# A change to a kernel

A Trainium2 kernel in raw Bass. Each change is traced through the code before it is run; then its result is given, and at the end why.

## The inputs

From the reference program:

~~~python
D_MODEL = 1024
BATCH = 1
SEQ = 512
DEPTH = 2
DEC_BATCH = 8
DEC_SEQ = 16
PAST_LEN = 256
CHUNK = 64
HEAD_DIM = 64
N_MLSTM_HEADS = 4
N_ATT_HEADS = 8
N_POOL_GROUPS = 4
POOL_GROUP_DIM = 64
POOL_WINDOWS = (2, 4, 8, 16)
POOL_HIST = 15
D_MLSTM = N_MLSTM_HEADS * HEAD_DIM
D_ATT = N_ATT_HEADS * HEAD_DIM
D_POOL = N_POOL_GROUPS * POOL_GROUP_DIM
D_MIX = D_MLSTM + D_ATT + D_POOL
N_IDX_HEADS = 4
D_IDX = 64
TOPK_MAX = 256
IDX_QBLK = 32
N_BUCKETS = 32
MAX_DISTANCE = 128
D_FF = 2816
N_EXPERTS = 8
TOP_K = 2
D_FF_EXPERT = 1408
N_DENSE = (DEPTH + 1) // 2
N_MOE = DEPTH // 2
D_IN = 4 * D_MLSTM + 2 * N_MLSTM_HEADS + 3 * D_ATT + N_IDX_HEADS * D_IDX + D_IDX + N_IDX_HEADS + D_POOL
FORGET_BIAS = 3.0
EPS = 1e-6
kernel_name = 'hybrid_streaming_mlstm_dsa_pool_step'
_drawn_inputs = setup_inputs
def setup_inputs(seed: int = 0) -> dict:
    key = jax.random.key(seed)
    keys = list(jax.random.split(key, 40))
    counter = [0]
    def nrm(shape, scale=1.0):
        k = keys[counter[0]]
        counter[0] += 1
        return jax.random.normal(k, shape, jnp.float32) * scale
    D = D_MODEL
    inputs = {
        'x_prompt': nrm((BATCH, SEQ, D)),
        'x_sample': nrm((DEC_BATCH, DEC_SEQ, D)),
        'c_prompt': nrm((BATCH, D)),
        'c_sample': nrm((DEC_BATCH, D)),
        'cache_k': nrm((DEPTH, DEC_BATCH, PAST_LEN, N_ATT_HEADS, HEAD_DIM)),
        'cache_v': nrm((DEPTH, DEC_BATCH, PAST_LEN, N_ATT_HEADS, HEAD_DIM)),
        'cache_kidx': nrm((DEPTH, DEC_BATCH, PAST_LEN, D_IDX)),
        'state_C': nrm((DEPTH, DEC_BATCH, N_MLSTM_HEADS, HEAD_DIM, HEAD_DIM), 0.5),
        'state_n': nrm((DEPTH, DEC_BATCH, N_MLSTM_HEADS, HEAD_DIM)),
        'state_m': nrm((DEPTH, DEC_BATCH, N_MLSTM_HEADS)),
        'state_pool': nrm((DEPTH, DEC_BATCH, POOL_HIST, D_POOL)),
        'rel_bias': nrm((N_BUCKETS, N_ATT_HEADS), 0.5),
        'norm_g': 1.0 + nrm((DEPTH, 2, D), 0.02),
        'w_ada': nrm((DEPTH, D, 6 * D), 0.5 * D ** -0.5),
        'b_ada': nrm((DEPTH, 6 * D), 0.02),
        'w_in': nrm((DEPTH, D, D_IN), D ** -0.5),
        'b_gates': jnp.concatenate([nrm((DEPTH, N_MLSTM_HEADS), 0.1),
                                    FORGET_BIAS + nrm((DEPTH, N_MLSTM_HEADS), 0.1)], axis=-1),
        'w_pool': nrm((DEPTH, N_POOL_GROUPS, POOL_GROUP_DIM, POOL_GROUP_DIM), POOL_GROUP_DIM ** -0.5),
        'pool_scale': 1.0 + nrm((DEPTH, D_POOL), 0.02),
        'w_out': nrm((DEPTH, D_MIX, D), D_MIX ** -0.5),
        'w1': nrm((N_DENSE, D, D_FF), D ** -0.5),
        'w3': nrm((N_DENSE, D, D_FF), D ** -0.5),
        'w2': nrm((N_DENSE, D_FF, D), D_FF ** -0.5),
        'w_router': nrm((N_MOE, D, N_EXPERTS), D ** -0.5),
        'b_router': nrm((N_MOE, N_EXPERTS), 0.01),
        'we1': nrm((N_MOE, N_EXPERTS, D, D_FF_EXPERT), D ** -0.5),
        'we3': nrm((N_MOE, N_EXPERTS, D, D_FF_EXPERT), D ** -0.5),
        'we2': nrm((N_MOE, N_EXPERTS, D_FF_EXPERT, D), D_FF_EXPERT ** -0.5),
        'final_g': 1.0 + nrm((D,), 0.02),
    }
    return inputs
def setup_inputs(seed=0):
    import zlib
    import numpy as np
    out = dict(_drawn_inputs(seed))
    spreads = {}
    factors = {'pool_scale': 4.941, 'b_router': 5.067, 'final_g': 2.933}
    for name, (base, spread) in spreads.items():
        noise = np.random.default_rng([zlib.crc32(name.encode()), seed]).standard_normal(out[name].shape)
        drawn = base * np.exp(spread * noise) if base else spread * noise
        out[name] = __import__('jax').numpy.asarray(drawn.astype(out[name].dtype))
    for name, factor in factors.items():
        out[name] = (out[name] * factor).astype(out[name].dtype)
    return out
~~~

## The kernel

This version passes the check below. Parts that the changes do not touch are left out, as marked.

~~~python
import math
from contextlib import ExitStack
import numpy as np
import concourse.bass as bass
from concourse import mybir
P = 128
D = 1024
KD = D // P
TP = 512
NB, TS = 8, 16
T = TP + NB * TS
NT = T // P
NTP = TP // P
DEPTH = 2
# ... lines 15 to 23 left out
FE = 1408
NF = FE // P
NE = 8
RIDERS = 32
PASS = P + RIDERS
# ... lines 29 to 31 left out
MOST_PASSES = MOST_RIDDEN + LEAST_RIDDEN
MAX_PASSES = MOST_PASSES + 1
# ... lines 34 to 66 left out
NPLACE = 9
AHEAD = 4
UP_ROWS, DOWN_ROWS = 2 * KD, NF
# ... lines 70 to 76 left out
LOOK = 5
# ... lines 78 to 127 left out
    def add(self, name, n=1):
# ... lines 129 to 163 left out
def build(nc, a, c, o, d):
# ... lines 165 to 173 left out
    with ctx:
        def sb(name, shape):
            return ctx.enter_context(nc.sbuf_tensor(name, shape, F32))
        def sem(name):
            return ctx.enter_context(nc.semaphore(name))
        def along(ap, axis, n):
            u = ap.unsqueeze(axis)
            s = list(u.shape)
            s[axis] = n
            return u.broadcast_to(s)
        XT = sb("residual_t", [P, KD, T])
        MOD = sb("modulation_t", [P, DEPTH, 6 * KD, 1 + NB])
        VEC = sb("vectors_t", [P, 2 * P])
        ident = sb("ident", [P, P])
# ... lines 188 to 201 left out
        TABLE = ctx.enter_context(nc.sbuf_tensor("token_table", [P, 2, MAX_PASSES], I32))
        PASSES = ctx.enter_context(nc.sbuf_tensor("passes", [1, 32], I32))
# ... lines 204 to 206 left out
        SUM4 = sb("group_sums", [P, 1 + NB])
# ... lines 208 to 251 left out
        _, DENSE_PRODUCT, _, SG = r(NF, HALF), r(NF, HALF), r(2, SLOT), r(2, HALF)
        r = carver(REG)
        _, _, _, PRODUCT, SGM = r(FE), r(6, FE), r(2 * NF, P), r(FE), r(FE)
# ... lines 255 to 259 left out
        _, XR, ACTR, GR_RIDERS, YB_RIDERS = r(2 * KD, P), r(KD, RIDERS), r(3, P), r(D), r(D // 4)
        GATE_ROWS, GATES_SPREAD = h(2, D), h(KD, P)
        h = carver(HTf)
        SHIFT_ROWS, _, SHIFT_SPREAD = h(2, D), h(2, D), h(KD, P)
# ... lines 264 to 274 left out
        CH, DC, DCX = g(2, 12, parts=MH), g(12, parts=MH), g(MH, 12, parts=MH)
        RW = carver(REG)(3, T, parts=MH)
        tail = [carver(WR[:, s, KD * 256:]) for s in range(NSLOT)]
        AR, ML, MT = (tail[s](PADS, parts=MH) for s in range(3))
# ... lines 279 to 282 left out
        MQM, CPR, CTP = g(2, NB, P), g(MH, HD, parts=HD + 1), g(2, HD + 1)
        NMX, DM = g(MH, P, parts=MH), [g(MH, P), tail[3](MH, P)]
# ... lines 285 to 287 left out
        CS = m(NB, MH, HD, parts=HD + 1)
# ... lines 289 to 294 left out
        QM, _, RL = MQM, g(2 * NB * P + 512), g(2, TP)
# ... lines 296 to 307 left out
        KV_PLACES = len(KVS)
# ... lines 309 to 311 left out
        PO = carver(SEL)(2, T)
        WINDOWS = [WR[:, s, KD * 256:KD * 256 + HIST + TP] for s in range(NSLOT)]
        h = carver(HTf)
        PHI, WP = h(2, P, parts=NB * HIST), h(2, HD)
        KOUT, KIO, PUO = h(NT, NH * HD), h(NT, HD), h(2, 2 * P)
        g = carver(TMP)
        NTS, _ = g(P), g(2 * TP)
# ... lines 319 to 323 left out
        SS, SQ, DENSE_NTS, DIAG, NT2 = g(T), g(T), g(P), g(NT, P), g(2, TP)
        ROOTS = DIAG.rearrange("p t j -> p (t j)")
        ROOT, SQUARES, TOKEN_ROOT = (VEC[:, 160 + NT * i:160 + NT * (i + 1)] for i in range(3))
        g = carver(TMP)
# ... lines 328 to 335 stand in the diff
        REACHED, OF_PASS, OF_REST = g(2, NT, MAX_PASSES + 1), g(2, NT, MAX_PASSES), g(2, NT, PASS)
        CNT, OVER, BEYOND = g(NE), g(NE), g(NE)
# ... lines 338 to 344 stand in the diff
        mix_memory.__exit__(None, None, None)
        scratch_memory.__exit__(None, None, None)
        hidden_memory.__exit__(None, None, None)
        lower_memory = nc.sbuf_tensor("hidden_lower_parts", [P, KD, T], F32R)
# ... lines 349 to 353 left out
        _, HI_IN_SCRATCH = z(SCRATCH - 3 * FE), z(3, FE)
        upper_memory = nc.sbuf_tensor("upper_parts", [P, KD, T], F32R)
# ... lines 356 to 365 left out
        _, HI_IN_REGION, ACTH, ACTL = r(FE), r(6, FE), r(NF, P), r(NF, P)
        r = carver(REGR)
        DENSEH, DENSEL, DENSE_WHI = r(NF, HALF), r(NF, HALF), r(2, SLOT)
        r = carver(REGR)
        MIXH, OUT_WHI = r(KD, T), r(2, KD * 256)
# ... lines 371 to 376 left out
        before_ring = 2 * KD * T + SCRATCH
# ... lines 378 to 383 left out
        ctx.enter_context(nc.sbuf_tensor("before_expert_lower", [P, before_ring], F32))
        ERL = ctx.enter_context(nc.sbuf_tensor("expert_lower", [P, NPLACE, FE], F32R))
        ctx.enter_context(nc.sbuf_tensor("after_expert_lower", [P, NSLOT * SLOT + REGION - NPLACE * FE], F32))
        PS = ctx.enter_context(nc.psum_tensor("banks", [P, 8, 512], F32))
        for_act, for_dve = sem("banks_for_act"), sem("banks_for_dve")
# ... lines 389 to 428 left out
        one_hots_ready, table_ready = sem("one_hots_ready"), sem("table_ready")
        masks_ready, slots_ready = sem("masks_ready"), sem("slots_ready")
# ... lines 431 to 456 left out
        before = [1] * ADA_FIRST
# ... lines 458 to 473 left out
        tiles = lambda t: slice(t * P, (t + 1) * P)
# ... lines 475 to 495 left out
        def by_batch(ap):
            return ap.rearrange("p (b t) -> p b t", t=TS)
# ... lines 498 to 500 left out
        def _(sp):
# ... lines 502 to 513 left out
            def cols(w, spans):
                total = sum(s[1] for s in spans)
                def parts(slot):
# ... lines 517 to 567 left out
            sp.wait_ge(slots_ready, 1)
# ... lines 569 to 571 left out
            def expert_rows(e, up):
                nonlocal q
                w1, w3, w2 = (x[bass.ds(e, 1), :, :, :].rearrange("e p k n -> p (e k) n") for x in by_row)
                for src in [(w1, w3)[which][:, k, :] for k, which in UP_ORDER] if up else [w2[:, f, :] for f in range(NF)]:
# ... lines 576 to 580 left out
                    place = q % NPLACE
                    q += 1
                    sp.dma_start(ER[:, place, 0:src.shape[1]], src).then_inc(expert_in[place], 16)
# ... lines 584 to 601 left out
        def _(pool):
# ... lines 603 to 629 left out
            for l in range(DEPTH):
# ... lines 631 to 660 left out
                def load_keys(b):
                    place = b % KV_PLACES
                    load(keys_in[place],
                         (KVS[place][:, 0, :, :], a["cache_k"][l, b, :, :, :].rearrange("(t p) h d -> p t (h d)", p=P)))
                def load_values(b):
                    place = b % KV_PLACES
# ... lines 667 to 697 left out
                if l % 2:
                    pool.wait_ge(router_parts_ready, PLACE_CLEARED)
                    load(router_in,
                         (WRT[:, :, 0:NE], a["w_router"][l // 2, :, :].rearrange("(k p) e -> p k e", p=P)),
                         (BRB[:, :], a["b_router"][l // 2:l // 2 + 1, :].broadcast_to([P, NE])),
                         (BEFORE[:, :], c["before"]), (PNUM[:, :], c["pass_numbers"]), (TOKF[:, :], c["token_ids"]),
                         (SNUM[:, :], c["slot_numbers"]), (PFIRST[:, :], c["pass_firsts"]))
# ... lines 705 to 716 left out
                if l % 2:
# ... lines 718 to 720 left out
                    y_of = d["y_rows"].rearrange("(i p) n -> i p n", p=PASS)
                    def know(columns, at, known):
                        nc.gpsimd.tensor_copy(IDX[:, columns], TABLE[:, columns, at].rearrange("p r i -> p (r i)")).then_inc(tokens_copied, 1)
                        pool.wait_ge(tokens_copied, known)
                        nc.gpsimd.tensor_tensor(NOTE[:, 0:1], ident[:, 0:1], ident[:, 0:1], ALU.add).then_inc(tokens_known, 1)
                    def gather():
                        pool.indirect_dma_start(GR[:, :], None, d["h_rows"],
                                                bass.IndirectOffsetOnAxis(ap=IDX[:, 0:1], axis=0),
                                                bounds_check=T - 1).then_inc(gathered_in, 16)
                    def gather_riders():
                        pool.indirect_dma_start(GR_RIDERS[0:RIDERS, :], None, d["h_rows"],
                                                bass.IndirectOffsetOnAxis(ap=IDX[0:RIDERS, 1:2], axis=0),
                                                bounds_check=T - 1).then_inc(riders_in, 16)
# ... lines 734 to 741 left out
                    pool.wait_ge(table_ready, 1)
                    pool.wait_ge(h_rows_out, 16 * NTP)
                    pool.wait_ge(moe_y_out, 16)
                    know(slice(0, 1), slice(0, 1), 1)
                    gather()
                    pool.wait_ge(table_ready, 2)
                    know(slice(1, 2), slice(0, 1), 2)
                    gather_riders()
                    load(router_in, (FINAL_ROW, a["final_g"].rearrange("(one n) -> one n", one=1).broadcast_to([P, D])))
                    ridden = pool.value_load(PASSES[0:1, RIDDEN_TRIPS_AT:RIDDEN_TRIPS_AT + 1],
                                             min_val=LEAST_RIDDEN - 2, max_val=MOST_RIDDEN - 2)
                    trips = pool.value_load(PASSES[0:1, TRIPS_AT:TRIPS_AT + 1], min_val=LEAST_PASSES - 2, max_val=MOST_PASSES - 2)
                    for first in (1, 2):
# ... lines 755 to 785 left out
                    nc.gpsimd.tensor_tensor(NOTE[:, 0:1], ident[:, 0:1], ident[:, 0:1], ALU.add)
                    after(f"ffn{l}")
                    for t in range(NT):
                        for dst, slot in ((YA, SLOT1), (YC, SLOT2)):
                            pool.indirect_dma_start(
                                dst[:, t, :], None, d["y_rows"],
                                bass.IndirectOffsetOnAxis(ap=slot[:, t:t + 1], axis=0),
                                bounds_check=MAX_PASSES * PASS - 1).then_inc(pair_in[t], 16)
# ... lines 794 to 798 left out
        def _(pe):
            n = Tally()
            holder = [None] * 8
            signals = {"act": (for_act, act_drained), "dve": (for_dve, dve_drained)}
# ... lines 803 to 805 left out
            def take(s, inc=1):
                wait(s, n.add(s.name, inc))
# ... lines 808 to 819 left out
            def mm(out, lhsT, rhs, first, last):
                return nc.tensor.matmul(out, lhsT, rhs, start=first, stop=last)
# ... lines 822 to 948 left out
            for l in range(DEPTH):
# ... lines 950 to 1062 left out
                for t in range(NT):
# ... lines 1064 to 1080 left out
                    for pair in range(2):
                        columns = slice(pair * (HD + 1), (pair + 1) * (HD + 1))
# ... lines 1083 to 1282 left out
                def pool_products(k, columns, out):
                    for half in range(2):
                        at = slice(half * HD, (half + 1) * HD)
                        ins = mm(out[at, :], WP[at, k, :], PO[at, k, columns], True, True)
# ... lines 1287 to 1291 left out
                for k in range(2):
                    ins = tr(PS[:, 6, k * NB * HIST:(k + 1) * NB * HIST], PHI[:, k, :])
# ... lines 1294 to 1303 stand in the diff
                    claim(4 + k)
                    hand(pool_products(k, slice(0, TP), PS[:, 4 + k, :]), "act", 4 + k)
# ... lines 1306 to 1321 left out
                def logit_products(ks):
                    for k in ks:
                        wait(residual_ready, RESIDUALS_BEFORE[f"out{l}"] + k + 1)
                        ins = mm(PS[32 * (k % 4):32 * (k % 4 + 1), 1, :], WRT_GAINED[:, k, :], XT[:, k, 0:TP], k < 4, k >= 4)
# ... lines 1326 to 1341 left out
                else:
# ... lines 1343 to 1345 left out
                    for k in range(KD):
                        ins = mm(PS[32 * (k % 4):32 * (k % 4 + 1), 2, 0:P], WRT[:, k, :], XGS[:, k, :], k < 4, k >= 4)
                    hand(ins, "dve", 2)
                    claim(3)
# ... lines 1350 to 1356 stand in the diff
                    spread_roots()
                if l % 2:
                    for u, b in enumerate((1, 2, 6, 7)):
                        kind, half = divmod(u, 2)
                        claim(b)
                        for j in range(4):
                            k = 4 * half + j
                            columns = SHIFT_SPREAD[:, k, :] if kind else MOD[:, l, 3 * KD + k, 0:1].broadcast_to([P, P])
                            ins = mm(PS[:, b, tiles(j)], columns, ident[:, :], True, True)
                        hand(ins, "act", b)
                    def turn_gained(t):
                        for half in range(2):
                            b = 4 + (2 * t + half) % 4
                            claim(b)
                            for j in range(4):
                                k = 4 * half + j
                                if t < NTP:
                                    ins = mm(PS[:, b, tiles(j)], XT[:, k, tiles(t)], GAIN_DIAGONALS[:, k, :], True, True)
# ... lines 1375 to 1387 stand in the diff
                        claim(b)
                        for j in range(4):
                            ins = tr(PS[:, b, tiles(j)], XT[:, 4 * half + j, tiles(t)])
                        hand(ins, "act", b)
                    for b, rest in enumerate((slice(0, P), slice(P, PASS))):
                        take(one_hots_ready)
                        claim(b)
                        for i in range(2):
                            for t in range(NT):
                                ins = mm(PS[0:rest.stop - rest.start, b, 0:MAX_PASSES], OF_REST[:, i, t, rest], OF_PASS[:, i, t, :],
# ... lines 1398 to 1400 left out
                if l % 2:
# ... lines 1402 to 1407 left out
                    place = 0
# ... lines 1409 to 1412 left out
                    def weight_parts():
                        nonlocal place
                        take(expert_split)
                        at = place % NPLACE
                        place += 1
# ... lines 1418 to 1427 left out
                    def turn_riders(bank):
                        wait(riders_in, riders.add("riders_in", 16))
                        claim(bank)
                        for k in range(KD):
                            ins = mm(PS[:, bank, RIDERS * k:RIDERS * (k + 1)], GR_RIDERS[0:RIDERS, tiles(k)], ident[0:RIDERS, 0:RIDERS], True, True)
# ... lines 1433 to 1453 left out
                    def ride(row, up_row=None, down_row=None):
                        at = row % NPLACE
                        landed = 16 * (row // NPLACE + 1)
                        wait(expert_in[at], landed if riders.i is None else riders.i * (16 * PASS_ROWS // NPLACE) + landed)
                        if down_row is None:
                            k, which = UP_ORDER[up_row]
                            b, width, starts, first, last = 3 + 4 * which, RIDER_COLS, RIDER_AT, k == 0, k == KD - 1
                            stationary = [XR[:, k, :]] * 4
                            if up_row == 0:
                                wait(riders_ready, riders.value("riders_ready"))
                        else:
                            b, width, starts, first, last = 2, D // 4, range(0, D, D // 4), down_row == 0, down_row == NF - 1
                            group, j = RIDER_BLOCK[down_row]
                            stationary = [ACTR[:, j, RIDERS * group:RIDERS * (group + 1)]] * 4
                            if down_row == 0:
                                wait(rider_product_ready, riders.value("rider_product_ready"))
                        if first:
                            claim(b)
                        for g in range(4):
                            ins = mm(PS[RIDERS * g:RIDERS * (g + 1), b, 0:width], stationary[g],
                                     ER[:, at, starts[g]:starts[g] + width], first, last)
                        ins.then_inc(rows_ridden, 1)
                        if last:
                            made = {2: rider_y_ready, 3: rider_silu_made, 7: rider_product_made}[b]
                            holder[b] = (made, riders.add(made.name))
                    def up(ridden, following):
                        wait(rows_split, n.value("rows_split"))
                        for c in range(UP_ROWS):
                            k, which = UP_ORDER[c]
                            w = weight_parts()
                            for part in PART_ORDER:
# ... lines 1485 to 1491 left out
                                if k == KD - 1:
                                    ins.then_inc((gates_summed, ups_summed)[which], 1)
# ... lines 1494 to 1503 stand in the diff
                        banks = (0, 1) if ridden else (3, 7)
                        for f in range(NF):
# ... lines 1506 to 1508 left out
                            for half, b in enumerate(banks):
                                if f == 0:
                                    claim(b)
                                begin, ins = product(PS[:, b, :], [x[:, f, :] for x in (ACTH, ACTL)],
                                                     [x[:, half * 512:(half + 1) * 512] for x in w], f == 0, f == NF - 1)
                                free_place(begin)
                                if f == NF - 1:
# ... lines 1516 to 1525 stand in the diff
                                turn_riders(3)
                            if products and f in (4, 8):
# ... lines 1528 to 1532 left out
                    for u, unit in enumerate(LATE_ROWS):
                        b = u % 6
                        claim(b)
                        for j in range(4):
                            if unit[0] == "gates":
# ... lines 1538 to 1540 left out
                                columns = MOD[:, l, 5 * KD + k, 0:1].broadcast_to([P, P]) if unit[1] == 0 else GATES_SPREAD[:, k, :]
                                ins = mm(PS[:, b, tiles(j)], columns, ident[:, :], True, True)
                            else:
                                ins = tr(PS[:, b, tiles(j)], XT[:, 4 * unit[1] + j, tiles(unit[0])])
                        holder[b] = hand(ins, KEPT_BY[u], b)
                    n.add("moe_y_ready", 2)
# ... lines 1547 to 1558 stand in the diff
                    turn_rider_product()
                    up(True, True)
# ... lines 1561 to 1575 left out
                    with pe.Fori(0, ridden) as i:
# ... lines 1577 to 1580 left out
                        place = 2 * UP_ROWS
# ... lines 1582 to 1587 left out
                    place = 2 * UP_ROWS
# ... lines 1589 to 1593 left out
                    with pe.Fori(ridden + 2, trips) as i:
                        n.again(i)
                        place = 2 * UP_ROWS
# ... lines 1597 to 1600 left out
                    place = 2 * UP_ROWS
# ... lines 1602 to 1681 left out
        def _(act):
            n = Tally()
            def take(s, inc=1):
                act.wait_ge(s, n.add(s.name, inc))
            def func(out, in_, f, **kw):
                return nc.scalar.activation(out, in_, f, **kw)
            def copy(out, in_):
                return func(out, in_, ACT.Copy)
            def drained(ins):
                ins.then_inc(act_drained, 1)
            def link(ins):
                ins.then_inc(act_link, 1)
                take(act_link)
            def also(s):
                act.drain().then_inc(s, 1)
# ... lines 1697 to 1751 left out
            def root(bank=0):
                func(SQUARES[:, 0:1], eps[:, 0:1], ACT.Sqrt)
                take(for_act)
                drained(func(ROOT, PS[:, bank, 0:NT], ACT.Sqrt, scale=1.0 / D, bias=eps[:, 0:1]))
# ... lines 1756 to 1790 left out
            for l in range(DEPTH):
# ... lines 1792 to 2012 left out
                if l % 2:
                    for u, b in enumerate((1, 2, 6, 7)):
                        kind, half = divmod(u, 2)
                        take(for_act)
                        drained(copy(SHIFT_ROWS[:, kind, half * TP:(half + 1) * TP], PS[:, b, :]))
# ... lines 2018 to 2024 left out
                if l % 2:
# ... lines 2026 to 2029 left out
                    place = 0
                    def upper(columns):
# ... lines 2032 to 2035 left out
                        copy(expert_upper(at)[:, 0:columns], ER[:, at, 0:columns]).then_inc(expert_rounded, 1)
# ... lines 2037 to 2039 left out
                    def turned_riders(bank):
                        act.wait_ge(riders_turned, riders.add("riders_turned"))
                        copy(XR[:, :, :].rearrange("p k t -> p (k t)"), PS[:, bank, 0:KD * RIDERS]).then_inc(riders_ready, 1)
# ... lines 2043 to 2104 left out
                    with act.Fori(0, ridden) as i:
# ... lines 2106 to 2108 left out
                        place = 2 * UP_ROWS + AHEAD
# ... lines 2110 to 2114 left out
                    place = 2 * UP_ROWS + AHEAD
# ... lines 2116 to 2121 left out
                    with act.Fori(ridden + 2, trips) as i:
                        n.again(i)
                        place = 2 * UP_ROWS + AHEAD
# ... lines 2125 to 2128 left out
                    place = 2 * UP_ROWS + AHEAD
# ... lines 2130 to 2152 left out
                for it in range(4):
# ... lines 2154 to 2170 left out
                    ahead = [lambda m: None, lambda m: square("dense", m, halves(it // 2))][it % 2]
# ... lines 2172 to 2195 left out
        def _(dve):
            n = Tally()
            v = nc.vector
            def take(s, inc=1):
                dve.wait_ge(s, n.add(s.name, inc))
            def link(ins):
                ins.then_inc(dve_link, 1)
                take(dve_link)
            def drained(ins, then_read=False):
                ins.then_inc(dve_drained, 1)
                k = n.add("dve_drained")
                if then_read:
                    dve.wait_ge(dve_drained, k)
            def also(s):
                dve.drain().then_inc(s, 1)
# ... lines 2211 to 2213 left out
            def copy(out, in_):
                return v.tensor_copy(out, in_)
            def tt(out, x, y, op):
                return v.tensor_tensor(out, x, y, op)
# ... lines 2218 to 2241 left out
            def inverse_roots():
                take(root_ready)
                link(v.reciprocal(ROOT, ROOT))
                tt(DIAG[:, :, :], along(ident[:, :], 1, NT), along(ROOT, 2, P), ALU.mult).then_inc(diag_ready, 1)
# ... lines 2246 to 2281 left out
            for l in range(DEPTH):
# ... lines 2283 to 2343 left out
                def beside(name, part):
# ... lines 2345 to 2353 left out
                    if (name, part) == ("mo", 0):
                        take(decays_log_ready)
                        tt(DCX[:, :, :], along(DC[:, :], 1, MH), delta4[:, :, 0:12], ALU.mult).then_inc(decay_rows_ready, 1)
# ... lines 2357 to 2367 left out
                def evict(kind, name, part, banks, who):
# ... lines 2369 to 2372 left out
                    if kind == "f":
                        if name == "pu":
                            copy(PUP[:, part, HIST + HALF:], PS[:, b, 0:TP - HALF])
                            drained(copy(PUS[:, part, :, HIST:], by_batch(PS[:, b, TP - HALF:HALF])))
# ... lines 2377 to 2534 left out
                for u in range(PAIR_UNITS + 1):
# ... lines 2536 to 2552 left out
                    if u >= 1:
# ... lines 2554 to 2558 left out
                        tt(pr, pr, along(SUMR[:, r, :], 2, w), ALU.mult).then_inc(probs_ready, 1)
# ... lines 2560 to 2585 left out
                for u in range(NB + 1):
# ... lines 2587 to 2589 left out
                    if u < NB:
                        r = u % 2
                        take(for_dve)
# ... lines 2593 to 2622 left out
                for k in range(2):
                    ins = copy(by_batch(POOL_ROWS[:, k, :]), PUS[:, k, :, HIST:])
# ... lines 2625 to 2630 stand in the diff
                lower(0)
                for k in range(6):
                    lower_of_mix(k)
                take(for_dve)
                drained(copy(KIO[:, :, :], PS[:, 2, 0:NT * HD].rearrange("p (t d) -> p t d", t=NT)))
                take(for_dve)
                for k in range(2):
# ... lines 2638 to 2645 stand in the diff
                sample_windows()
                lower(1)
                take(for_dve)
# ... lines 2649 to 2652 left out
                for m in range(KD):
                    if m in (2, 4):
                        lower(m // 2 + 1)
                    take(for_dve)
# ... lines 2657 to 2661 left out
                    drained(tt(by_batch(NTS[:, :]), by_batch(PS[:, b + 1, rest:HALF]), along(gate[:, 1:], 2, TS), ALU.mult), True)
# ... lines 2663 to 2673 left out
                if l % 2:
                    tt(by_sample(XGS), by_sample(XT[:, :, SAMPLE]), sample_vectors(l, 4), ALU.mult).then_inc(router_parts_ready, 1)
                    for x in (RLG, RT8, RU8):
                        v.memset(x[:, :, :], MARK)
                    take(for_dve)
                    drained(copy(LOGT[:, 0:TP], PS[:, 1, :]))
                    also(logits_out)
                    take(for_dve)
                    drained(copy(LOGT[:, TP:], PS[:, 2, 0:P]))
                    also(logits_out)
                    take(root_ready)
                    link(v.reciprocal(ROOT, ROOT))
# ... lines 2686 to 2688 left out
                def sample_step(step, rows, roots):
                    if step == 0:
                        return tt(by_sample(rows), by_sample(XT[:, :, SAMPLE]), sample_vectors(l, 4), ALU.mult)
                    if step == 1:
                        return tt(rows, rows, along(roots, 1, KD), ALU.mult)
                    return tt(by_sample(HT[:, :, SAMPLE]), by_sample(rows), sample_vectors(l, 3), ALU.add)
                if l == 0:
                    lower_of_dense(0, 2)
                if l % 2 == 0:
# ... lines 2698 to 2705 stand in the diff
                            take(shift_rows_ready)
                        take(for_dve)
                        drained(stt(HRB[:, t, at], PS[:, 4 + (2 * t + half) % 4, :], ROOT[:, t:t + 1], SHIFT_ROWS[:, t // NTP, at],
                                    ALU.mult, ALU.add))
                        if half:
                            also(h_rows_ready)
                    for t in range(NT):
                        ins = v.max(TT8[:, t, :], RLG[:, t, 0:NE])
# ... lines 2714 to 2717 left out
                    for t in range(NT):
                        ins = v.match_replace(RM1[:, t, :], RT8[:, t, :], RLG[:, t, :], MARK)
# ... lines 2720 to 2723 left out
                    v.tensor_scalar(RMK[:, :, :], RM2[:, :, 0:NE], MARK, None, ALU.is_equal)
                    link(v.tensor_scalar(RM2[:, :, NE:], RM1[:, :, 0:NE], MARK, None, ALU.is_equal))
                    copy(MS[:, :, :], RMK[:, :, :])
                    v.memset(MSUM[:, 0, :], 0.0)
                    link(tt(RMK[:, :, :], RMK[:, :, :], RM2[:, :, NE:], ALU.subtract))
# ... lines 2729 to 2736 stand in the diff
                    RIDDEN_OF, PLAIN_OF = OF_KIND[:, 0, :], OF_KIND[:, 1, :]
                    link(v.tensor_scalar(PLAIN_OF, CNT[:, :], float(PASS), 1.0, ALU.is_gt, ALU.add))
                    for full in range(2, -(-T // PASS)):
                        link(stt(PLAIN_OF, CNT[:, :], float(full * PASS), PLAIN_OF, ALU.is_gt, ALU.add))
                    link(stt(OVER[:, :], PLAIN_OF, -float(P), CNT[:, :], ALU.mult, ALU.add))
                    link(v.tensor_scalar(RIDDEN_OF, OVER[:, :], 0.0, None, ALU.is_gt))
                    for full in range(1, T // PASS):
                        link(stt(RIDDEN_OF, OVER[:, :], float(full * RIDERS), RIDDEN_OF, ALU.is_gt, ALU.add))
                    link(tt(PLAIN_OF, PLAIN_OF, RIDDEN_OF, ALU.subtract))
                    for kind in range(2):
                        ins = v.tensor_tensor_scan(CUM[:, kind, :], ones[:, 0:NE], OF_KIND[:, kind, :], 0.0, ALU.mult, ALU.add)
                    link(ins)
                    v.tensor_scalar(PASSES_OF[:, 0:1], CUM[:, 0, NE - 1:NE], float(LEAST_RIDDEN), None, ALU.max)
                    v.tensor_scalar(PASSES_OF[:, 1:2], CUM[:, 1, NE - 1:NE], float(LEAST_PLAIN), None, ALU.max)
# ... lines 2751 to 2753 left out
                    v.tensor_scalar(OFF[:, :, :], OFF[:, :, :], float(PASS), None, ALU.mult)
                    link(v.tensor_scalar(BEYOND[:, :], RIDDEN_OF, float(PASS), None, ALU.mult))
                    link(tt(BEHIND[:, :, :], SLOT_OF[:, :, :], along(BEYOND[:, :], 1, NT), ALU.subtract))
                    tt(SLOT_OF[:, :, :], SLOT_OF[:, :, :], along(OFF[:, 0, :], 1, NT), ALU.add)
                    tt(PLAIN_SLOT[:, :, :], BEHIND[:, :, :], along(OFF[:, 1, :], 1, NT), ALU.add)
                    link(v.tensor_scalar(STEPS[:, :, :], BEHIND[:, :, :], float(P), None, ALU.is_ge))
                    for full in range(2, T // P):
                        link(stt(STEPS[:, :, :], BEHIND[:, :, :], float(full * P), STEPS[:, :, :], ALU.is_ge, ALU.add))
                    link(stt(PLAIN_SLOT[:, :, :], STEPS[:, :, :], float(RIDERS), PLAIN_SLOT[:, :, :], ALU.mult, ALU.add))
# ... lines 2763 to 2765 left out
                    tt(RM1[:, :, 0:NE], SLOT_OF[:, :, :], RM2[:, :, NE:], ALU.mult)
                    link(tt(RM1[:, :, NE:], SLOT_OF[:, :, :], RMK[:, :, :], ALU.mult))
                    v.reduce_sum(S1F[:, :], RM1[:, :, 0:NE], AX)
                    link(v.reduce_sum(S2F[:, :], RM1[:, :, NE:], AX))
                    link(tt(REACHED[:, :, :, :], along(S12[:, :, :], 3, MAX_PASSES + 1),
                            along(along(PFIRST[:, :], 1, NT), 1, 2), ALU.is_ge))
                    tt(OF_PASS[:, :, :, :], REACHED[:, :, :, 0:MAX_PASSES], REACHED[:, :, :, 1:], ALU.subtract)
                    link(v.reduce_sum(REST[:, :, :], REACHED[:, :, :, 1:], AX))
                    tt(OF_PASS[:, :, :, :], OF_PASS[:, :, :, :], along(along(TOKF[:, :], 1, 2), 3, MAX_PASSES), ALU.mult)
                    link(stt(REST[:, :, :], REST[:, :, :], -float(PASS), S12[:, :, :], ALU.mult, ALU.add))
# ... lines 2776 to 2781 stand in the diff
                    link(v.reduce_sum(ETABF[:, :, :], ETAB[:, :, :, :], AX))
                    link(tt(ETABF[:, 0, :], ETABF[:, 0, :], ETABF[:, 1, :], ALU.add))
                    link(v.tensor_scalar(ETABF[:, 1, :], PNUM[:, :], PASSES_OF[0:1, 0:1], -float(NE), ALU.is_ge, ALU.mult))
                    link(tt(ETABF[:, 0, :], ETABF[:, 0, :], ETABF[:, 1, :], ALU.add))
                    v.tensor_scalar(ETABF[:, 0, :], ETABF[:, 0, :], float(NE - 1), None, ALU.min)
# ... lines 2787 to 2789 left out
                    copy(PASSES[:, RIDDEN_TRIPS_AT:TRIPS_AT + 1], TRIPSF[:, :])
                    copy(PASSES[:, 1:MOST_PASSES + 2], ETABF[:, 0, :])
# ... lines 2792 to 2806 stand in the diff
                    link(tt(GB[:, :], GA[:, :], E2[:, :], ALU.mult))
                    stage(f"route{l}")
                if l % 2:
# ... lines 2810 to 2813 left out
                    place = 0
                    def lower(columns, ridden):
                        nonlocal place
                        at = place % NPLACE
                        place += 1
# ... lines 2819 to 2821 left out
                        tt(ERL[:, at, 0:columns], ER[:, at, 0:columns], expert_upper(at)[:, 0:columns].bitcast(F32), ALU.subtract)\
# ... lines 2823 to 2834 left out
                    def up(ridden, following, following_ridden, behind_down=True):
                        for c in range(UP_ROWS):
                            if c + AHEAD < UP_ROWS:
                                lower(FE, ridden)
                            else:
                                lower(following, following_ridden)
# ... lines 2841 to 2853 left out
                    def down(ridden, rows, products, following, stored, rows_bank):
                        for f in range(NF):
                            if f + AHEAD < NF:
                                lower(D, ridden)
                            elif following:
# ... lines 2859 to 2870 left out
                    copy(GATES_SPREAD.rearrange("p k (b t) -> p k b t", t=TS), along(MOD[:, l, 5 * KD:6 * KD, 1:], 3, TS)).then_inc(gates_spread, 1)
# ... lines 2872 to 2882 left out
                    with dve.Fori(0, ridden) as i:
# ... lines 2884 to 2886 left out
                        place = 2 * UP_ROWS + AHEAD
# ... lines 2888 to 2891 left out
                    place = 2 * UP_ROWS + AHEAD
# ... lines 2893 to 2896 left out
                    with dve.Fori(ridden + 2, trips) as i:
                        n.again(i)
                        place = 2 * UP_ROWS + AHEAD
# ... lines 2900 to 2902 left out
                    place = 2 * UP_ROWS + AHEAD
# ... lines 2904 to 3029 left out
~~~

## The check

Each version is built for the chip and then run in the instruction-level simulator with its race detector on. The run must end, and the outputs must be finite and agree with the reference within bounds. A version can fail by a data race, a semaphore race, a deadlock, NaN or inf, wrong values, a read of memory that it has not written, or a refusal by the build. The simulator fills memory that was never written with NaN and refuses most reads of bytes that still belong to an earlier tile.

## Change 1, to the kernel above

~~~diff
--- before.py
+++ after.py
@@ -328,8 +328,7 @@
         RLG, RM1, RM2, RMK = g(NT, 16), g(NT, 16), g(NT, 16), g(NT, 8)
         TT8, RT8, RU8, E2, GA, GB = g(NT, 8), g(NT, 8), g(NT, 8), g(NT), g(NT), g(NT)
         BRB, WRT, BEFORE, PNUM, TOKF = g(NE), g(KD, 32), g(P), g(MOST_PASSES + 1, parts=1), g(NT)
-        SNUM, PFIRST, LOGIT_SHIFTS = g(PASS), g(MAX_PASSES + 1), g(NT, NE)
-        assert LOGIT_SHIFTS.offset < 1100
+        SNUM, PFIRST, LOGIT_SHIFTS, BATCH_COLUMNS = g(PASS), g(MAX_PASSES + 1), g(NE, parts=1 + NB), g(P, parts=1 + NB)
         MS, MSUM, SLOT_OF, S12 = g(NT, NE), g(NT + 1, NE), g(NT, NE), g(2, NT)
         S1F, S2F = S12[:, 0, :], S12[:, 1, :]
         REST = g(2, NT)
@@ -338,7 +337,7 @@
         OF_KIND, CUM, OFF, PASSES_OF = g(2, NE), g(2, NE), g(2, NE), g(2)
         BEHIND, STEPS, PLAIN_SLOT = g(NT, NE), g(NT, NE), g(NT, NE)
         ETAB, ETABF, TRIPSF = g(2, MOST_PASSES + 1, NE, parts=1), g(2, MOST_PASSES + 1, parts=1), g(2, parts=1)
-        WRT_GAINED, LOGT = g(KD, 32), g(T)
+        WRT_GAINED, LOGT = g(KD, 32), OF_REST.rearrange("p i t s -> p (i t s)")[:, 0:T]
         GAIN_DIAGONALS = MVA_MO[:, 0:KD * P].rearrange("p (k c) -> p k c", k=KD)
         region_memory.__exit__(None, None, None)
         ring_memory.__exit__(None, None, None)
@@ -1294,10 +1293,8 @@
                 if l % 2:
                     take(router_in, 112)
                     wait(router_parts_ready, SHIFT_SPREAD_MADE)
-                    for kind in range(2):
-                        for k in range(KD):
-                            columns = SHIFT_SPREAD[:, k, :] if kind else MOD[:, l, 3 * KD + k, 0:1].broadcast_to([P, P])
-                            ins = mm(PS[:, 6, 256 + kind * NE:256 + (kind + 1) * NE], columns, WRT[:, k, 0:NE], k == 0, k == KD - 1)
+                    for k in range(KD):
+                        ins = mm(PS[0:1 + NB, 6, 256:256 + NE], MOD[:, l, 3 * KD + k, :], WRT[:, k, 0:NE], k == 0, k == KD - 1)
                 hand(ins, "dve", 6)
                 take(pooled_ready)
                 for k in range(2):
@@ -1350,7 +1347,9 @@
                     for t in range(NT):
                         if t in (0, NTP):
                             take(logits_out)
-                        ins = mm(PS[:, 3, t * NE:(t + 1) * NE], LOGT[:, tiles(t)], SUM4[:, 0:NE], True, True)
+                        mm(PS[:, 3, t * NE:(t + 1) * NE], LOGT[:, tiles(t)], SUM4[:, 0:NE], True, True)
+                    mm(PS[:, 3, 64:64 + NE], ident[0:1 + NB, 0:1].broadcast_to([1 + NB, P]), LOGIT_SHIFTS[:, :], True, True)
+                    ins = mm(PS[:, 3, 64 + NE:64 + 2 * NE], BATCH_COLUMNS[:, :], LOGIT_SHIFTS[:, :], True, True)
                     hand(ins, "dve", 3)
                 stage(f"out{l}")
                 if l % 2 == 0:
@@ -1375,13 +1374,12 @@
                                 else:
                                     ins = tr(PS[:, b, tiles(j)], XGS[:, k, :])
                             hand(ins, "dve", b)
-                    turn_gained(0)
                     take(masks_ready)
                     claim(3)
                     mm(PS[:, 3, 0:NT * NE], BEFORE[:, :], MS[:, :, :].rearrange("p t e -> p (t e)"), True, False)
                     mm(PS[:, 3, 0:NT * NE], ones[:, :], MSUM[:, 0:NT, :].rearrange("p t e -> p (t e)"), False, True)
                     hand(mm(PS[:, 3, 64:64 + NE], ones[:, :], MSUM[:, NT, :], True, True), "dve", 3)
-                    for t in range(1, NT):
+                    for t in range(NT):
                         turn_gained(t)
                     for u, (t, half) in enumerate(EARLY_ROWS):
                         b = 4 + (2 * NT + u) % 4
@@ -1494,10 +1492,11 @@
                                     made = (silu_made, product_made)[which]
                                     holder[b] = (made, n.add(made.name))
                             release[0] = True
-                            if ridden and c + LOOK < UP_ROWS:
-                                ride(place - 1 + LOOK, up_row=c + LOOK)
-                            if following and c + LOOK >= UP_ROWS:
-                                ride(place - 1 + LOOK, down_row=c + LOOK - UP_ROWS)
+                            for ahead in range(c + LOOK, c + LOOK + 2) if c % 2 else ():
+                                if ridden and ahead < UP_ROWS:
+                                    ride(place - 1 + ahead - c, up_row=ahead)
+                                if following and UP_ROWS <= ahead < UP_ROWS + LOOK:
+                                    ride(place - 1 + ahead - c, down_row=ahead - UP_ROWS)
                             if c == 13:
                                 turn_rows(0, 0)
                     def down(ridden, rows, products):
@@ -1516,10 +1515,11 @@
                                     ins.then_inc(down_summed, 1)
                                     holder[b] = (moe_y_ready, n.add("moe_y_ready"))
                             release[0] = True
-                            if ridden and f + LOOK < NF:
-                                ride(place - 1 + LOOK, down_row=f + LOOK)
-                            if rows == "ridden" and f + LOOK >= NF:
-                                ride(place - 1 + LOOK, up_row=f + LOOK - NF)
+                            for ahead in range(f + LOOK, f + LOOK + 2) if f % 2 == 0 else ():
+                                if ridden and ahead < NF:
+                                    ride(place - 1 + ahead - f, down_row=ahead)
+                                if rows == "ridden" and ahead >= NF:
+                                    ride(place - 1 + ahead - f, up_row=ahead - NF)
                             if rows and f == 0:
                                 turn_rows(1, 7 if ridden else 0)
                             if rows == "ridden" and f == 1:
@@ -1547,12 +1547,12 @@
                     for half in range(2):
                         turn_rows(half, 6 + half)
                     turn_riders(5)
-                    for c in range(LOOK):
+                    for c in range(LOOK + 1):
                         ride(c, up_row=c)
                     up(True, False)
                     turn_rows(1, 1)
                     turn_riders(3)
-                    for c in range(LOOK):
+                    for c in range(LOOK + 1):
                         ride(place + c, up_row=c)
                     for part in range(3):
                         turn_product(part)
@@ -2625,6 +2625,7 @@
                 ins.then_inc(pool_rows_ready, 1)
                 if l % 2:
                     v.memset(WRT[:, :, :], 0.0).then_inc(router_parts_ready, 1)
+                    copy(by_batch(BATCH_COLUMNS[:, :]), along(ident[0:1 + NB, 1:1 + NB], 2, TS))
                     by_token = lambda i: along(MOD[:, l, i * KD:(i + 1) * KD, 1:], 3, TS)
                     copy(SHIFT_SPREAD.rearrange("p k (b t) -> p k b t", t=TS), by_token(3)).then_inc(router_parts_ready, 1)
                     tt(GAIN_DIAGONALS, along(ident[:, :], 1, KD), along(MOD[:, l, 4 * KD:5 * KD, 0], 2, P), ALU.mult)
@@ -2638,8 +2639,7 @@
                     ins = copy(PUS[:, k, :, 0:HIST], PS[:, 6, k * NB * HIST:(k + 1) * NB * HIST].rearrange("p (b t) -> p b t", b=NB))
                 if l % 2:
                     dve.wait_ge(router_in, 112)
-                    tt(LOGIT_SHIFTS[:, 0:NTP, :], along(PS[:, 6, 256:256 + NE], 1, NTP), along(BRB[:, :], 1, NTP), ALU.add)
-                    ins = tt(LOGIT_SHIFTS[:, NTP, :], PS[:, 6, 256 + NE:256 + 2 * NE], BRB[:, :], ALU.add)
+                    ins = tt(LOGIT_SHIFTS[:, :], PS[0:1 + NB, 6, 256:256 + NE], BRB[0:1 + NB, :], ALU.add)
                 drained(ins, True)
                 if l % 2:
                     tt(WRT_GAINED[:, :, :], WRT[:, :, :], along(MOD[:, l, 4 * KD:5 * KD, 0], 2, 32), ALU.mult).then_inc(router_parts_ready, 1)
@@ -2698,8 +2698,9 @@
                     take(for_dve)
                 if l % 2:
                     take(for_dve)
-                    drained(tt(RLG[:, :, 0:NE], PS[:, 3, 0:NT * NE].rearrange("p (t e) -> p t e", t=NT), along(ROOT, 2, NE), ALU.mult), True)
-                    link(tt(RLG[:, :, 0:NE], RLG[:, :, 0:NE], LOGIT_SHIFTS[:, :, :], ALU.add))
+                    link(tt(RLG[:, :, 0:NE], PS[:, 3, 0:NT * NE].rearrange("p (t e) -> p t e", t=NT), along(ROOT, 2, NE), ALU.mult))
+                    tt(RLG[:, 0:NTP, 0:NE], RLG[:, 0:NTP, 0:NE], along(PS[:, 3, 64:64 + NE], 1, NTP), ALU.add)
+                    drained(tt(RLG[:, NTP, 0:NE], RLG[:, NTP, 0:NE], PS[:, 3, 64 + NE:64 + 2 * NE], ALU.add), True)
                     def token_row(t, half):
                         at = slice(half * TP, (half + 1) * TP)
                         if t == half == 0:
@@ -2729,8 +2730,6 @@
                     for t in range(NT):
                         link(tt(MSUM[:, t + 1, :], MSUM[:, t, :], MS[:, t, :], ALU.add))
                     also(masks_ready)
-                    token_row(0, 0)
-                    token_row(0, 1)
                     take(for_dve)
                     copy(SLOT_OF[:, :, :], PS[:, 3, 0:NT * NE].rearrange("p (t e) -> p t e", t=NT))
                     drained(copy(CNT[:, :], PS[:, 3, 64:64 + NE]), True)
@@ -2776,6 +2775,15 @@
                     for rest in (slice(0, P), slice(P, PASS)):
                         tt(OF_REST[:, :, :, rest], along(along(SNUM[:, rest], 1, NT), 1, 2),
                            along(REST[:, :, :], 3, rest.stop - rest.start), ALU.is_equal).then_inc(one_hots_ready, 1)
+                    for t in range(NT):
+                        token_row(t, 0)
+                        token_row(t, 1)
+                    take(for_dve)
+                    drained(copy(TABLE[:, 0, :], PS[:, 0, 0:MAX_PASSES]))
+                    also(table_ready)
+                    take(for_dve)
+                    drained(copy(TABLE[0:RIDERS, 1, :], PS[0:RIDERS, 1, 0:MAX_PASSES]))
+                    also(table_ready)
                     for kind in range(2):
                         ins = tt(ETAB[:, kind, :, :], along(CUM[0:1, kind, :], 1, MOST_PASSES + 1), along(PNUM[:, :], 2, NE), ALU.is_le)
                     link(ins)
@@ -2792,15 +2800,6 @@
                     copy(SLOT1[:, :], S1F[:, :])
                     copy(SLOT2[:, :], S2F[:, :])
                     also(slots_ready)
-                    for t in range(1, NT):
-                        token_row(t, 0)
-                        token_row(t, 1)
-                    take(for_dve)
-                    drained(copy(TABLE[:, 0, :], PS[:, 0, 0:MAX_PASSES]))
-                    also(table_ready)
-                    take(for_dve)
-                    drained(copy(TABLE[0:RIDERS, 1, :], PS[0:RIDERS, 1, 0:MAX_PASSES]))
-                    also(table_ready)
                     take(pair_exp_ready)
                     link(v.tensor_scalar(GA[:, :], E2[:, :], 1.0, None, ALU.add))
                     link(v.reciprocal(GA[:, :], GA[:, :]))
~~~

### Trace

1. Hunks in order.
- TMP carve: `LOGIT_SHIFTS` goes from [P, NT, NE] to [9, NE]. `BATCH_COLUMNS` [9, P] is new and the offset assert is gone.
- `LOGT` becomes the first 640 floats of `OF_REST`.
- PE bank 6: one group of 8 products with M=9 replaces two groups with M=128.
- PE bank 3: two products are added at columns 64 to 79.
- `turn_gained(0)` moves behind the mask products.
- `up` and `down` issue `ride` in pairs, and the prologues issue `LOOK + 1` = 6 rides.
- DVE builds `BATCH_COLUMNS`, makes [9, 8] shifts, and adds the shifts from bank 3.
- `token_row(0, ·)` is removed from behind the masks. All token rows and both `TABLE` copies move ahead of `ETAB`, `PASSES`, `SLOT1`, `SLOT2` and `slots_ready`.

2. TMP offsets. The three 16-wide arrays take 240 floats, RMK 40, the three 8-wide ones 120, and E2, GA, GB 15: 415. BRB, WRT and BEFORE reach 807. PNUM, TOKF, SNUM and PFIRST add MOST_PASSES+1, 5, 160 and MOST_PASSES+2. `LOGIT_SHIFTS` thus starts at 975 + 2·MOST_PASSES, and `BATCH_COLUMNS` ends at 1111 + 2·MOST_PASSES. With 15 passes that end is 1141, below the 1152 where the `NTS, _` carve ends. The terms that make up MOST_PASSES and the users above 1152 are left out. Total space shrinks: +96 for the shift, −640 for `LOGT`.

3. Does `LOGT` over `OF_REST` collide? PE reads `LOGT` in the bank 3 products, handed to DVE. DVE executes `take(for_dve)` before routing, and writes `OF_REST` much later, so those two uses are ordered. Whether square buffers of the out projection still occupy those bytes when `LOGT` is written cannot be settled, since lines 319 to 323 and 1343 to 1345 are left out.

4. Shift values. `MOD[:, l, 3 * KD + k, :]` is [P, 9], so bank 6 receives 9 rows: prompt, then eight samples. DVE adds `BRB[0:9]` and finishes with `drained(ins, True)`. `ident[0:9, 0:1]` broadcast to 128 columns selects row 0 for every prompt token. `BATCH_COLUMNS[k, m]` is 1 when k = 1 + m // 16, which selects the row for sample token m. Both match the old sums.

5. Are these new stationary operands ready? DVE writes `BATCH_COLUMNS` and `LOGIT_SHIFTS` before it writes `LOGT` and drains for `logits_out`. PE executes `take(logits_out)` at t=0 and t=4 before the two new products. Their [9, ·] shapes agree in K. The `also` drain leaves the engine idle before its increment, so the writes are covered.

6. Bank 3 layout and flags. Token products occupy columns 0 to 39 and the new ones 64 to 79. Every product is a complete group with start=True. The Trainium skill's PSUM page says a first matmul clears bits of the bank, not data, so finished columns survive. In bank 6 the shift group follows the two transposes, whose data also survives. On DVE the first `tt` is linked; the next two write disjoint RLG rows and each reads one PSUM tensor. `drained(..., True)` closes them.

7. Reordered `for_dve` hands. PE now hands bank 3 masks, then 10 token halves, then the table banks 0 and 1. DVE takes masks, then 10 halves, then two tables. The orders agree. At t=2 PE claims bank 4 and needs t=0 drained; DVE reaches t=0 after the one-hots with no printed take from PE in between. Both `one_hots_ready` increments precede the token rows. No cycle appears.

8. Rides, up. Prologue rows are 0 to 5. c=1 issues 6 and 7, c=9 issues 14 and 15, c=11 issues down rows 0 and 1, c=13 issues 2 and 3, and c=15 issues 4 while the bound 21 drops the other. For down, f=0 issues 5 and 6, f=4 issues 9 and 10, f=6 issues next rows 0 and 1, and f=10 issues 4 and 5. The next up resumes at 6. The furthest row is place − 1 + 6, within the 9 places. No row is missing or repeated. `place - 1 + ahead - c` names that very row, because `weight_parts` has already advanced `place`.

9. Ride banks. Up row 0 claims bank 3 at f=6 and up row 8 claims bank 7 at c=3 of the next up; `turn_rows(1, 7)` at f=0 and `turn_riders(3)` come earlier. Down row 0 still claims bank 2 at c=11, as before. This closes as far as the printed lines go.

10. What did the old order of DVE guarantee? `copy(PASSES[:, RIDDEN_TRIPS_AT:TRIPS_AT + 1], TRIPSF[:, :])` stood before `also(slots_ready)`, then the token rows, then both `also(table_ready)`. A wait for table_ready ≥ 1 therefore also covered `PASSES`. Now both increments of `table_ready` come first, followed by the `ETAB` comparison, two reductions, several linked operations, and only then the `PASSES` copies.

11. Who reads `PASSES`? GpSimd runs `pool.wait_ge(table_ready, 1)`, `h_rows_out`, `moe_y_out`, `know`, `gather()`, `pool.wait_ge(table_ready, 2)`, `know`, `gather_riders()`, a load of `FINAL_ROW`, then `ridden = pool.value_load(PASSES[0:1, RIDDEN_TRIPS_AT:...])` and `trips`. No wait on `slots_ready` is printed between the table wait and these reads. The diff alters no GpSimd line.

12. Could another wait order it? `tokens_copied` is incremented by GpSimd itself. `h_rows_out` follows `h_rows_ready`, which DVE now raises before `PASSES`. Nothing printed ties `moe_y_out` to the later copies. Lines 734 to 741 are left out and could hold a slots wait, but one placed there would cancel the early gather that the move makes possible. SP has its own `sp.wait_ge(slots_ready, 1)`, which covers SP only.

13. How would it show? After table_ready reaches 2, DVE has roughly a dozen small operations left and GpSimd has a copy, an add and two DMA issues. The times are close, and no printed line orders the copy against the load. A late write would let the load read a count never written; in either timing the two accesses to `PASSES` are unordered.

14. Weighing. The router algebra, hand order and ride schedule close. The `LOGT` alias is a lesser open risk. The first fault expected is the unordered DVE write and GpSimd read of `PASSES`, which the race detector should report. An unwritten read is the alternative form, and a hidden slots wait is the main way to a pass.

Verdict before the run: it fails with a data race (chance of passing: 36 in 100).

### Result

The version read memory that it had not written, or went out of bounds.

~~~text
RuntimeError: Attempt to read data for sbuf tensor passes (id: 26) accessed memory that's uninitialized
~~~

## Trying a fix

Steps 10, 11 and 13 found this: tensor `passes` (id 26) is `PASSES`, and its uninitialized read is most likely GpSimd's `value_load`. The repair must order that load behind `slots_ready`; a wait after both gathers keeps them early.

~~~diff
--- before.py
+++ after.py
@@ -747,4 +747,5 @@
                     know(slice(1, 2), slice(0, 1), 2)
                     gather_riders()
+                    pool.wait_ge(slots_ready, 1)
                     load(router_in, (FINAL_ROW, a["final_g"].rearrange("(one n) -> one n", one=1).broadcast_to([P, D])))
                     ridden = pool.value_load(PASSES[0:1, RIDDEN_TRIPS_AT:RIDDEN_TRIPS_AT + 1],
~~~

DVE drains before it raises `slots_ready`, so both `value_load` calls now follow the `PASSES` copies. The load of `FINAL_ROW` also regains its old order behind the routing writes. No printed DVE step before `slots_ready` waits for GpSimd, so a cycle is unlikely. The risks are left-out reads of `PASSES` on PE or ACT that wait for `table_ready` only, the early gather's destination, and the `LOGT` alias. Chance of passing: 77 in 100.

The patched version passed the check.

The pass confirms that GpSimd had lacked a wait ahead of its two loads; the patched version was not run on a chip. The patch cures the fault and keeps both gathers early. Its wait also holds back the `FINAL_ROW` load, as the old order did. A wait between that load and the first `value_load` would order `PASSES` too, but the place of `FINAL_ROW` is not printed, so whether its load may run ahead of the routing writes stays open. The try's sentence that no printed DVE step before `slots_ready` waits for GpSimd is false: `dve.wait_ge(router_in, 112)` waits for loads that GpSimd issues. Those loads stand ahead of the new wait in GpSimd's order, so they close no cycle. That PE or ACT might read `PASSES` behind `table_ready` was a guess at left-out lines.

## Why change 1 failed

The deciding rule comes from the code together with the Trainium skill's overview: engines run in parallel and are ordered only through semaphores. Before the change DVE wrote `PASSES`, then raised `slots_ready`, then `table_ready`, so the table wait covered the loads by position alone. A chip could be harmed too: where the load comes first, a stale `ridden` or `trips` sets the wrong loop counts on GpSimd.

The trace in hindsight. Steps 10 to 13 reached the cause; the form was ranked wrongly in step 14 and in the verdict. Step 10 counts "two reductions" before the `PASSES` copies, but only one, `v.reduce_sum(ETABF[:, :, :], ...)`, is printed there. Step 14 says "The first fault expected is the unordered DVE write and GpSimd read", reported by the race detector, and calls the unwritten read "the alternative form". It was assumed that the detector speaks before the memory check. The printed code showed two adjacent copies into `PASSES` and no earlier fill, and after the second `also(table_ready)` DVE still had the `ETAB` comparisons, a reduction and a chain of linked operations to run before them. GpSimd had two small operations per `know` and DMA issues, which do not wait for data. A read that comes first finds NaN-filled bytes, which is the unwritten read.

Step 13's "roughly a dozen small operations" and "The times are close" were estimates; part of that chain is left out.

The `LOGT` alias of step 3 is also in the patched version, which passed.

To carry over. When a semaphore increment is moved ahead of other writes on its engine, list every buffer its waiters read and check that each write still precedes an increment they wait for. If the late buffer has no earlier write, expect a read of unwritten memory where the reader's path is the shorter.
